# A change to a kernel

A Trainium2 kernel in Tile. Each change is traced through the code before it is run; then its result is given, and at the end why.

## The inputs

From the reference program:

~~~python
D_MODEL = 2048
BATCH = 1
SEQ = 128
DEPTH = 4
DEC_BATCH = 1
DEC_SEQ = 256
PAST_LEN = 128
GRID_W = 64
N_MIXERS = 3
HEAD_DIM = 128
EPS = 1e-6
NEG_INF = -1e30
ROPE_THETA = 10000.0
WIN_HEADS = D_MODEL // HEAD_DIM
WIN_KV_HEADS = WIN_HEADS // 4
WIN_WIDTH = WIN_HEADS * HEAD_DIM
WIN_KV_WIDTH = WIN_KV_HEADS * HEAD_DIM
WINDOW = 128
BLOCK = 128
NAT_HEADS = D_MODEL // HEAD_DIM
NAT_WIDTH = NAT_HEADS * HEAD_DIM
NAT_ROWS = 8
NAT_COLS = 16
NAT_QCOLS = 16
NAT_KCOLS = NAT_QCOLS + NAT_COLS
GMLP_WIDTH = 2 * D_MODEL
GMLP_GROUPS = 16
CHUNK = 128
kernel_name = 'hybrid_diffusion_prefix_step'
_drawn_inputs = setup_inputs
def setup_inputs(seed: int = 0) -> dict:
    key = jax.random.key(seed)
    ks = iter(jax.random.split(key, 32))
    nrm = lambda shape: jax.random.normal(next(ks), shape, jnp.float32)
    n_win, n_nat, n_gm = _n_of_kind(0), _n_of_kind(1), _n_of_kind(2)
    d = D_MODEL
    return {
        'x_prompt': nrm((BATCH, SEQ, d)),
        'x_sample': nrm((DEC_BATCH, DEC_SEQ, d)),
        'cache_win_k': nrm((DEC_BATCH, n_win, PAST_LEN, WIN_KV_HEADS, HEAD_DIM)),
        'cache_win_v': nrm((DEC_BATCH, n_win, PAST_LEN, WIN_KV_HEADS, HEAD_DIM)),
        'cache_nat_k': nrm((DEC_BATCH, n_nat, PAST_LEN, NAT_HEADS, HEAD_DIM)),
        'cache_nat_v': nrm((DEC_BATCH, n_nat, PAST_LEN, NAT_HEADS, HEAD_DIM)),
        'c': nrm((DEC_BATCH, d)),
        'c_ctx': nrm((d,)),
        'norm_g': 1.0 + 0.02 * nrm((DEPTH, d)),
        'w_ada': nrm((DEPTH, d, 3 * d)) * (0.2 * d ** -0.5),
        'b_ada': 0.02 * nrm((DEPTH, 3 * d)),
        'win_w_in': nrm((n_win, d, 2 * WIN_WIDTH + 2 * WIN_KV_WIDTH)) * d ** -0.5,
        'win_q_norm': 1.0 + 0.02 * nrm((n_win, HEAD_DIM)),
        'win_k_norm': 1.0 + 0.02 * nrm((n_win, HEAD_DIM)),
        'win_sink': nrm((n_win, WIN_HEADS)),
        'win_w_out': nrm((n_win, WIN_WIDTH, d)) * WIN_WIDTH ** -0.5,
        'nat_w_in': nrm((n_nat, d, 4 * NAT_WIDTH)) * d ** -0.5,
        'nat_q_norm': 1.0 + 0.02 * nrm((n_nat, HEAD_DIM)),
        'nat_k_norm': 1.0 + 0.02 * nrm((n_nat, HEAD_DIM)),
        'nat_rel_bias': 0.5 * nrm((n_nat, NAT_HEADS, 2 * NAT_ROWS - 1, 2 * NAT_COLS - 1)),
        'nat_w_out': nrm((n_nat, NAT_WIDTH, d)) * NAT_WIDTH ** -0.5,
        'gmlp_w_in': nrm((n_gm, d, 3 * GMLP_WIDTH)) * d ** -0.5,
        'gmlp_ln_g': 1.0 + 0.02 * nrm((n_gm, GMLP_WIDTH)),
        'gmlp_ln_b': 0.02 * nrm((n_gm, GMLP_WIDTH)),
        'gmlp_w_s': nrm((n_gm, GMLP_GROUPS, CHUNK, CHUNK)) * CHUNK ** -0.5,
        'gmlp_b_s': 1.0 + 0.02 * nrm((n_gm, GMLP_GROUPS, CHUNK)),
        'gmlp_w_out': nrm((n_gm, GMLP_WIDTH, d)) * GMLP_WIDTH ** -0.5,
    }
def setup_inputs(seed=0):
    import zlib
    import numpy as np
    out = dict(_drawn_inputs(seed))
    spreads = {}
    factors = {'cache_win_k': 8.0,
     'cache_win_v': 8.0,
     'cache_nat_k': 8.0,
     'cache_nat_v': 8.0,
     'norm_g': 2.816,
     'win_q_norm': 8.0,
     'win_k_norm': 2.699,
     'win_sink': 64.0,
     'win_w_out': 3.019,
     'nat_q_norm': 8.0,
     'nat_k_norm': 2.992,
     'nat_rel_bias': 8.0,
     'nat_w_out': 4.09,
     'gmlp_ln_g': 8.0,
     'gmlp_ln_b': 8.0,
     'gmlp_b_s': 8.0}
    for name, (base, spread) in spreads.items():
        noise = np.random.default_rng([zlib.crc32(name.encode()), seed]).standard_normal(out[name].shape)
        drawn = base * np.exp(spread * noise) if base else spread * noise
        out[name] = __import__('jax').numpy.asarray(drawn.astype(out[name].dtype))
    for name, factor in factors.items():
        out[name] = (out[name] * factor).astype(out[name].dtype)
    return out
~~~

## The kernel

This version passes the check below. Parts that the changes do not touch are left out, as marked.

~~~python
from itertools import chain
import concourse.bass as bass
import concourse.tile as tile
from concourse import mybir
from concourse.masks import make_identity
F32 = mybir.dt.float32
F32R = mybir.dt.float32r
BF16 = mybir.dt.bfloat16
AF = mybir.ActivationFunctionType
ALU = mybir.AluOpType
AX = mybir.AxisListType
P = 128
T = 384
D = 2048
EPS = 1e-6
NEG = -1e30
NR, NH, NL = 4, 3, 3
ADA_SLACK = 1.2
HEAD_GAP = (3, 4, 4, 3)
WO_AT = (5, 10)
MAIN_CP = (2, 3)
R_AT = (1, 3, 5, 6, 8, 9, 11, 12)
TAIL = 2
PE_ADA = {1: (4, 5, 6, 7), 2: (6, 7), 3: (6, 7)}
CUT = (4, 7, 10)
RD, PD = 5, 2
NPAIR, NXP = 9, 4
def _bcast(ap, axis, n):
    a = [list(x) for x in ap.ap]
    a.insert(axis, [0, n])
    return bass.AP(ap.tensor, ap.offset, a)
class _Eng:
    def __init__(self, rec, name):
        self._r, self._n = rec, name
    def __getattr__(self, op):
        def f(*a, **k):
            self._r.ops.append((self._n, op, a, k))
        return f
class Rec:
    def __init__(self, nc):
        self.real, self.ops = nc, []
        for e in ("tensor", "vector", "scalar", "gpsimd", "sync"):
            setattr(self, e, _Eng(self, e))
    def emit(self):
        for e, op, a, k in self.ops:
            getattr(getattr(self.real, e), op)(*a, **k)
class Net:
    def __init__(self, tc, pool, psum, dram, a):
        self.tc, self.nc, self.a = tc, Rec(tc.nc), a
        self.pe_t = self.dve_t = self.act_t = self.slot_t = 0.0
        self.lr = {}
        def t(name, cols, dt=F32):
            return pool.tile([P, cols], dt, name=name, tag=name)
        self.pool, self.seq = pool, 0
        self.hH, self.hL = t("hH", 16 * T, F32R), t("hL", 16 * T, F32R)
        self.pm, self.px = list(range(NPAIR)), []
        self.xt = [None] * NXP
        self.raw = [t(f"raw{i}", 1024) for i in range(NR)]
        self.H = [t(f"H{i}", 1024, F32R) for i in range(NH)]
        self.L = [t(f"L{i}", 1024, F32R) for i in range(NL)]
        self.araw = [None, None]
        self.cbc = t("cbc", 2048)
        self.qT = t("qT", 2 * T, F32R)
        self.aux = t("aux", 1536)
        self.junk = t("junk", 1024, BF16)
        self.ident = t("ident", P)
        self.identR = t("identR", P, F32R)
        self.ones = t("ones", P)
        self.mask = t("mask", 256, F32R)
        self.sel = t("sel", 4)
        self.spad = t("spad", 64)
        self.sT = t("sT", 32)
        self.normg = t("normg", 64)
        self.bada = t("bada", 192)
        self.sink = t("sink", 32)
        self.gk, self.gq = t("gk", P), t("gq", P)
        self.ada = [t(f"ada{i}", 96) for i in range(2)]
        self.accA = t("accA", 32)
        self.Av = [t(f"Av{i}", 32) for i in range(2)]
        self.st = [t(f"st{i}", 12) for i in range(6)]
        self.st_i = 0
        self.sm = [t(f"sm{i}", 24) for i in range(2)]
        self.cqs = [t(f"cq{i}", 12) for i in range(4)]
        self.c12 = t("c12", 12)
        self.bn = t("bn", 3 * 8 * 6)
        self.mv = t("mv", 6)
        self.bk = [psum.tile([P, 512], F32, name=f"bk{i}", tag=f"bk{i}") for i in range(8)]
        self.srow = dram.tile([2, D], F32, name="srow", tag="srow")
        self.xs = dram.tile([P, 16 * T], F32, name="xs", tag="xs")
        self.misc = []
        self.headq, self.heads, self.head_gap = [], [], 99
        self.heads_done = 0
        self.convq, self.conv_limit, self.conv_done, self.burst = [], 0, 0, 1
        self.ada_half, self.ada_wait, self.ada_hold = -1, 0, False
        self.units, self.uw, self.ua, self.ur, self.nd, self.pos = [], 0, 0, 0, 0, 0
        self.r_done = self.r_bank = None
    @staticmethod
    def _n(ap):
        n = 1
        for s in ap.shape[1:]:
            n *= s
        return n
    def dma(self, out, in_):
        self.nc.sync.dma_start(out, in_)
    def _v(self, cost):
        self.dve_t = max(self.dve_t, self.slot_t) + cost
    def mm(self, out, lhsT, rhs, start, stop, **kw):
        self.pe_t += max(self._n(rhs) * (4 if rhs.dtype == F32 else 1), 128) / 2400 + 0.003
        self.nc.tensor.matmul(out, lhsT, rhs, start=start, stop=stop, **kw)
    def mm3(self, out, aH, aL, bH, bL, start, stop):
        self.mm(out, aH, bH, start, False)
        self.mm(out, aH, bL, False, False)
        self.mm(out, aL, bH, False, stop)
    def trR(self, out, in_):
        self.pe_t += 0.057
        self.nc.tensor.transpose(out.bitcast(F32R), in_, self.identR)
    def vtt(self, out, in0, in1, op):
        self._v(self._n(out) / 960 + 0.07)
        self.nc.vector.tensor_tensor(out=out, in0=in0, in1=in1, op=op)
    def vts(self, out, in0, s1, s2, op0, op1=None):
        self._v(self._n(out) / 1920 + 0.13)
        if op1 is None:
            self.nc.vector.tensor_scalar(out=out, in0=in0, scalar1=s1, scalar2=None, op0=op0)
        else:
            self.nc.vector.tensor_scalar(out=out, in0=in0, scalar1=s1, scalar2=s2, op0=op0, op1=op1)
    def vstt(self, out, in0, s, in1, op0, op1):
        self._v(self._n(out) / 960 + 0.13)
        self.nc.vector.scalar_tensor_tensor(out=out, in0=in0, scalar=s, in1=in1, op0=op0, op1=op1)
    def vttr(self, out, in0, in1, op0, op1, scalar, acc):
        self._v(self._n(out) / 960 + 0.13)
        self.nc.vector.tensor_tensor_reduce(out=out, in0=in0, in1=in1, op0=op0, op1=op1, scale=1.0,
                                            scalar=scalar, accum_out=acc)
    def vcopy(self, out, in_):
        self._v(self._n(out) / 960 + 0.07)
        self.nc.vector.tensor_copy(out, in_)
    def vmax(self, out, in_):
        self._v(self._n(in_) / 960 + 0.07)
        self.nc.vector.tensor_reduce(out=out, in_=in_, op=ALU.max, axis=AX.X)
    def act(self, out, in_, f=AF.Copy, **kw):
        self.act_t = max(self.act_t, self.slot_t) + self._n(in_) / 1190 + (0.25 if kw else 0.1)
        self.nc.scalar.activation(out, in_, f, **kw)
    def ev(self, out, in_):
        if self.act_t <= self.dve_t:
            self.act(out, in_)
        else:
            self.vcopy(out, in_)
    def split(self, h, l, src):
        self.act(h, src)
        self.vtt(l, src, h.bitcast(F32), ALU.subtract)
    def pow(self, out, in_):
        n = self._n(out)
        self.nc.gpsimd.tensor_tensor(out=out, in0=in_, in1=self.c12[:, :n], op=ALU.pow)
    def new(self, tag, cols, dt=F32):
        self.seq += 1
        return self.pool.tile([P, cols], dt, name=f"{tag}_{self.seq}", tag=tag)
    def palloc(self, pref="m", dt=F32):
        for p in ((self.px, self.pm) if pref == "x" else (self.pm, self.px)):
            if p:
                i = p.pop(0)
                return i, self.new(f"pair{i}", 1536, dt)
        raise RuntimeError("no pair free")
    def prel(self, pr):
        i = pr[0]
        (self.pm if i < NPAIR else self.px).append(i)
    def scratch(self):
        a, b, c, d = (self.new(n, 896) for n in ("Pt", "PH", "PTH", "PLT"))
        self.S, self.rbc = d[:, :T], d[:, T:2 * T]
        self.sqs, self.diag = (b[:, :T], c[:, 512:896]), b[:, T:2 * T]
        self.htmp = [a[:, :T], a[:, T:2 * T], b[:, :T]]
        self.arow = c[:, :256]
    def xc(self, b):
        return self.xt[b // 4][:, b % 4 * T:(b % 4 + 1) * T]
    def stat(self):
        self.st_i = (self.st_i + 1) % len(self.st)
        return self.st[self.st_i]
    def gbank(self):
        self.g_i = (self.g_i + 1) % len(self.gl)
        if self.gl[self.g_i] == self.r_bank:
            self.g_i = (self.g_i + 1) % len(self.gl)
        return self.bk[self.gl[self.g_i]]
    def abank(self):
        self.a_i = (self.a_i + 1) % len(self.al)
        return self.bk[self.al[self.a_i]]
    def banks(self, g, a):
        self.gl, self.al, self.g_i, self.a_i = g, a, -1, -1
    def start_stream(self, units):
        self.units = units
        self.idx, cnt = [], {"w": 0, "a": 0}
        for k, _ in units:
            k = "a" if k == "a" else "w"
            self.idx.append(cnt[k])
            cnt[k] += 1
        self.at = {q: [i for i, (k, _) in enumerate(units) if k == q] for q in "war"}
        self.freed, self.a_used = [False] * cnt["w"], 0
        self.at_a, self.a_last = {}, {}
        self.prepped = 0
    def a_place(self, n):
        if n < 64:
            n = n % 12
            return (f"pair{n}", 1536) if n < 8 else (("araw0", "araw1", "ck", "cv")[n - 8], 1024)
        n %= 11
        return (f"pair{n}", 1536) if n < 9 else (("ck", "cv")[n - 9], 1024)
    def slot(self, i):
        return self.at_a[i][:, :1024] if self.units[i][0] == "a" else self.raw[self.idx[i] % NR]
    def dma_upto(self, n):
        while self.nd <= n and self.nd < len(self.units):
            k, m = self.units[self.nd][0], self.idx[self.nd]
            if k != "a" and m >= NR and not self.freed[m - NR]:
                break
            if k == "a":
                tag, cols = self.a_place(m)
                if self.a_last.get(tag, -1) >= self.a_used:
                    break
                self.a_last[tag] = m
                self.at_a[self.nd] = self.new(tag, cols)
            self.dma(self.slot(self.nd), self.units[self.nd][1])
            self.nd += 1
    def prep(self, upto):
        while self.prepped <= upto and self.prepped < len(self.at["w"]):
            j = self.at["w"][self.prepped]
            if self.nd <= j:
                self.dma_upto(j)
            if self.nd <= j:
                return
            w = self.prepped
            self.split(self.H[w % NH], self.L[w % NL], self.slot(j))
            self.lr[w] = self.dve_t
            self.freed[self.idx[j]] = True
            self.prepped += 1
    def ahead(self, w):
        ws = self.at["w"]
        self.dma_upto(ws[min(w + RD, len(ws) - 1)])
    def take(self, pd=PD):
        w = self.uw
        self.uw += 1
        self.pos = self.at["w"][w] + 1
        self.slot_t = self.pe_t
        self.ahead(w)
        self.prep(w + pd)
        assert self.prepped > w
        self.ahead(w)
        self.pe_t = max(self.pe_t, self.lr[w])
        return self.H[w % NH], self.L[w % NL]
    def take_raw(self, k):
        n = self.ua if k == "a" else self.ur
        i = self.at[k][n]
        self.ahead(self.prepped - 1)
        self.dma_upto(i)
        assert self.nd > i
        if k == "a":
            self.ua += 1
        else:
            self.ur += 1
        return i, self.slot(i)
    def raw_done(self, i):
        if self.units[i][0] == "a":
            self.a_used += 1
        else:
            self.freed[self.idx[i]] = True
    def bg(self):
        self.step_r()
        self.step_heads()
        if max(self.dve_t, self.act_t) < self.pe_t + 2:
            self.step_misc()
        self.step_conv()
        self.step_ada()
    def step_misc(self):
        for g in list(self.misc):
            try:
                next(g)
            except StopIteration:
                self.misc.remove(g)
    def spawn(self, g):
        try:
            next(g)
        except StopIteration:
            return
        self.misc.append(g)
    def step_heads(self):
        self.head_gap += 1
        for g in list(self.heads):
            try:
                next(g)
            except StopIteration:
                self.heads.remove(g)
                self.heads_done += 1
        if self.headq and self.head_gap >= HEAD_GAP[self.ada_layer] and self.headq[0][0]():
            g = self.headq.pop(0)[1]()
            next(g)
            self.heads.append(g)
            self.head_gap = 0
    def step_conv(self, burst=0):
        n, burst = 0, burst or self.burst
        while self.convq and n < burst and self.conv_done < self.conv_limit:
            ready, src = self.convq[0]
            if not ready():
                return
            self.convq.pop(0)
            c = self.conv_done % 16
            self.split(self.hH[:, c * T:(c + 1) * T], self.hL[:, c * T:(c + 1) * T], src())
            self.conv_done += 1
            n += 1
    def force(self, what, cond):
        n = 0
        while not cond():
            n += 1
            assert n < 400, what
            self.step_heads()
            self.step_misc()
            if what == "conv":
                self.step_conv(8)
    @staticmethod
    def dve_chunks(l):
        return 16 - 2 * len(PE_ADA[l]) - (2 * len(MAIN_CP) if l == 1 else 0)
    def ada_plan(self):
        self.aseq = []
        segs = [(0, 2)] + [(l, p) for l in (1, 2, 3) for p in range(3)]
        for s, (l, p) in enumerate(segs):
            if p == 2:
                nbs = [32 + c for c in range(16)]
            else:
                nbs = [part * 16 + c for c in range(8 * p, 8 * p + 8) for part in range(2) if c < self.dve_chunks(l)]
            for n, half in enumerate((0, 1) if s % 2 == 0 else (1, 0)):
                self.aseq += [(l, p, nb, i, half, n) for i, nb in enumerate(nbs)]
        self.ada_at = self.ada_dma = 0
    def ada_fetch(self):
        while self.ada_dma < min(self.ada_at + 2, len(self.aseq)):
            l, _, nb, _, half, _ = self.aseq[self.ada_dma]
            self.araw[self.ada_dma % 2] = self.new(f"araw{self.ada_dma % 2}", 1024)
            self.dma(self.araw[self.ada_dma % 2], self.a["w_adaT"][l, nb, half])
            self.ada_dma += 1
    def ada_one(self):
        l, p, nb, i, half, second = self.aseq[self.ada_at]
        if half != self.ada_half:
            self.ada_half = half
            for cond in range(2):
                self.dma(self.cbc[:, cond * 1024:(cond + 1) * 1024],
                         self.srow[cond:cond + 1, half * 1024:(half + 1) * 1024].to_broadcast([P, 1024]))
            self.ada_wait = 1
            return
        r = self.araw[self.ada_at % 2]
        for cond in range(2):
# ... lines 343 to 345 left out
            else:
                init, out = self.bada[:, l * 48 + nb:l * 48 + nb + 1], acc
            self.vttr(self.junk, r, self.cbc[:, cond * 1024:(cond + 1) * 1024], ALU.mult, ALU.add, init, out)
        self.ada_at += 1
    def step_ada(self):
        if self.ada_at >= len(self.aseq) or self.ada_hold:
            return
        self.ada_fetch()
        if self.ada_wait > 0:
            self.ada_wait -= 1
            return
        l, p = self.aseq[self.ada_at][:2]
        if l > self.ada_layer + 1 or (self.ada_layer == 0 and (l, p) == (1, 2)):
            return
        if self.dve_t + 2.4 <= self.pe_t + ADA_SLACK:
            self.ada_one()
    def ada_need(self, l, p):
        while self.ada_at < len(self.aseq) and self.aseq[self.ada_at][:2] <= (l, p):
            self.ada_fetch()
            self.ada_one()
    def mod(self, l, p, cond, c):
        col = cond * 48 + p * 16 + c
        return self.ada[l % 2][:, col:col + 1]
    def make_A(self, l, c0=0, n=16):
        ada = self.ada[l % 2].rearrange("p (c m) -> p c m", c=2)
        av = self.Av[l % 2].rearrange("p (c m) -> p c m", c=2)
        g = _bcast(self.normg[:, l * 16 + c0:l * 16 + c0 + n], 1, 2)
        self.vstt(av[:, :, c0:c0 + n], ada[:, :, 16 + c0:16 + c0 + n], 1.0, g, ALU.add, ALU.mult)
    def setup(self):
        nc, a = self.nc, self.a
        self.scratch()
        craw, th = self.arow[:, :32], self.arow[:, 32:64]
        self.dma(craw, a["cT"])
        for i in range(NXP):
            self.xt[i] = self.new(f"pair{NPAIR + i}", 1536)
            self.dma(self.xt[i], a["xT"][:, i * 1536:(i + 1) * 1536])
        self.dma_upto(10)
        nc.scalar.dma_start(self.sel, a["sel"])
        self.act(th, craw, AF.Tanh, scale=0.5)
        make_identity(nc.real, self.ident)
        nc.vector.memset(self.ones, 1.0)
        nc.vector.memset(self.c12, -0.5)
        self.vstt(th, th, 1.0, craw, ALU.add, ALU.mult)
        self.vts(self.sT, th, 0.5, None, ALU.mult)
        self.pad_s()
        nc.scalar.dma_start(self.normg, a["normg"])
        nc.scalar.dma_start(self.bada, a["bada"])
    def pad_s(self):
        self.nc.vector.memset(self.spad, 0.0)
        self.vcopy(self.spad.rearrange("p (k m) -> p k m", m=32)[:, :, 0:2],
                   self.sT[:, :4].rearrange("p (k m) -> p k m", m=2))
    def setup2(self, step):
        crow, rtmp = self.cbc, self.aux
        if step == 0:
            self.dma(crow[0:2, :], self.a["crow"])
            self.dma(self.sink, bass.AP(self.a["sink"].tensor, 0, [[0, P], [1, 32]]))
            self.act(self.identR, self.ident)
        elif step < 3:
            r = crow[0:2, (step - 1) * 1024:step * 1024]
            self.act(rtmp[0:2, :1024], r, AF.Tanh, scale=0.5)
            self.vstt(rtmp[0:2, :1024], rtmp[0:2, :1024], 1.0, r, ALU.add, ALU.mult)
            self.vts(r, rtmp[0:2, :1024], 0.5, None, ALU.mult)
        elif step == 3:
            self.dma(self.srow, crow[0:2, :])
    def ssq(self, b, last):
        if b == 0:
            self.act(self.S, self.xc(b), AF.Square)
        else:
            self.sq = self.sqs[b % 2]
            self.act(self.sq, self.xc(b), AF.Square)
            if not last:
                self.vtt(self.S, self.S, self.sq, ALU.add)
    def rstd1(self, bank):
        st, st2 = self.stat(), self.stat()
        for n, src in enumerate((self.S, self.sq)):
            for t in range(3):
                self.mm(bank[:, t:t + 1], src[:, t * P:(t + 1) * P], self.ones[:, 0:1], n + t == 0, n + t == 3,
                        skip_group_check=True)
        self.vts(st[:, :3], bank[:, :3], 1.0 / D, EPS, ALU.mult, ALU.add)
        self.pow(st2[:, :3], st[:, :3])
        self.rst = st2
    def rstd2(self, bank):
        for t in range(3):
            d = self.diag[:, t * P:(t + 1) * P]
            self.vts(d, self.ident, self.rst[:, t:t + 1], None, ALU.mult)
            self.mm(bank[:, t * P:(t + 1) * P], self.ones, d, t == 0, t == 2, skip_group_check=True)
        self.act(self.rbc, bank[:, :T])
        self.rbank = bank
    def h_step(self, l, c, p):
        if c is not None:
            tmp = self.htmp[c % 3]
            self.vtt(tmp, self.xc(c), self.rbc if c > 1 else self.rbank[:, :T], ALU.mult)
            av = self.Av[l % 2]
            parts = [(lo, hi, av[:, k * 16 + c:k * 16 + c + 1], self.mod(l, 0, k, c)) for k, lo, hi in ((0, 0, P), (1, P, T))]
            if c % 2 == 0:
                for lo, hi, s, b in parts:
                    self.vts(tmp[:, lo:hi], tmp[:, lo:hi], s, b, ALU.mult, ALU.add)
        if p is not None:
            h = self.hH[:, p * T:(p + 1) * T]
            self.act(h, self.htmp[p % 3])
        if c is not None and c % 2:
            for lo, hi, s, b in parts:
                self.act(tmp[:, lo:hi], tmp[:, lo:hi], AF.Identity, scale=s, bias=b)
        if p is not None:
            self.vtt(self.hL[:, p * T:(p + 1) * T], self.htmp[p % 3], h.bitcast(F32), ALU.subtract)
    def h_ahead(self, l, load=None):
        self.ada_hold = True
        def step(c):
            if c == 8 and self.dve_chunks(l) > 8:
                self.ada_need(l, 1)
                self.make_A(l, 8, self.dve_chunks(l) - 8)
            if c <= 16:
                self.h_step(l, c if c < 16 else None, c - 1 if c else None)
        for c in range(3):
            step(c)
        def pre(j):
            if j in (1, 3):
                self.outs(j // 2)
            if j == 3 and load:
                load()
            step(2 * j + 3)
            step(2 * j + 4)
            if j == 6:
                self.ada_hold = False
            if j == 7:
                self.px = list(range(NPAIR, NPAIR + NXP))
        return pre
    def a_unit(self, bank, H, L, c0, start, stop):
        for j in range(8):
            c = c0 + j
            hh, hl = self.hH[:, c * T:(c + 1) * T], self.hL[:, c * T:(c + 1) * T]
            w = slice(j * P, (j + 1) * P)
            self.mm(bank[:, :T], H[:, w], hh, start and j == 0, False)
            self.mm(bank[:, :T], H[:, w], hl, False, False)
            self.mm(bank[:, :T], L[:, w], hh, False, stop and j == 7)
    def b_unit(self, bk3, H, L, k):
        for j in range(2):
            c = 2 * k + j
            w = slice(j * 512, (j + 1) * 512)
            for t in range(3):
                o = c * T + t * P
                self.mm3(bk3[t], self.hH[:, o:o + P], self.hL[:, o:o + P], H[:, w], L[:, w], c == 0, c == 15)
    def a_blocks(self, n, last=False):
        banks = [self.gbank() for _ in range(n)]
        for p in range(2):
            for i in range(n):
                H, L = self.take()
                self.a_unit(banks[i], H, L, p * 8, p == 0, p == 1)
                if p == 0:
                    if last and i == n - 1:
                        self.conv_limit, self.burst = 8, 4
                    self.bg()
                else:
                    yield banks[i]
    def b_block(self, pre=None):
        bk3 = [self.gbank() for _ in range(3)]
        for k in range(8):
            H, L = self.take()
            if pre:
                pre(k)
            self.b_unit(bk3, H, L, k)
            if k < 7:
                self.bg()
        return bk3
    def x_load(self, l, b):
        i = NPAIR + b // 4
        if b % 4 == 0:
            self.force("xpair", lambda: i in self.px)
            self.px.remove(i)
            self.xt[b // 4] = self.new(f"pair{i}", 1536)
        src = self.a["xT"] if l == 0 else self.xs
        self.dma(self.xc(b), src[:, b * T:(b + 1) * T])
    def w_out(self, l, parts, pairs):
        last = l == 3
        lag = []
        def store(b):
            self.dma((self.a["y"] if last else self.xs)[:, b * T:(b + 1) * T], self.xc(b))
        def flush():
            for b in lag:
                if b < 15 or last:
                    store(b)
                if not last:
                    self.ssq(b, b == 15)
            lag.clear()
        banks = self.bk[4:6]
        def units(n0, n1):
            for n in range(n0, n1):
                c, u = divmod(n, 8)
                self.pe_ada_unit(banks[c], u, *self.take_raw("a"))
                if n == 7:
                    self.act(self.arow, banks[0][:, :256])
        for b in range(3):
            self.x_load(l, b)
        for p in range(parts):
            self.force("conv", lambda: self.conv_done >= 8 * p + 8)
            self.burst = 1
            if p == parts - 1:
                for i in pairs:
                    self.prel(i)
                assert len(self.pm) == NPAIR, self.pm
                self.scratch()
            for b in range(16):
                H, L = self.take()
                if p == 0 and b < 13:
                    self.x_load(l, b + 3)
                flush()
                bank = self.gbank()
                self.a_unit(bank, H, L, (p % 2) * 8, True, True)
                for cond, lo, hi in ((0, 0, P), (1, P, T)):
                    xs = self.xc(b)[:, lo:hi]
                    self.vstt(xs, bank[:, lo:hi], self.mod(l, 2, cond, b), xs, ALU.mult, ALU.add)
                if p == parts - 1:
                    lag.append(b)
                if p == parts - 1 and b >= 12:
                    self.ada_hold = True
                if b < 15 or p < parts - 1:
                    self.bg()
                if p == parts - 1 and not last:
                    if b == 14:
                        units(0, CUT[0])
                    for n, cp in enumerate(PE_ADA[l + 1][:-2]):
                        if b == WO_AT[n]:
                            self.pe_ada_mm(self.bk[5])
                        elif b == WO_AT[n] + 1:
                            self.pe_ada_out(l + 1, cp, self.bk[5])
            self.conv_limit = max(self.conv_limit, 8 * p + 24)
        flush()
        if not last:
# ... lines 574 to 579 left out
            def outs(c):
                self.pe_ada_out(l + 1, PE_ADA[l + 1][c - 2], banks[c])
                if c == 0:
                    self.act(self.arow, banks[1][:, :256])
            self.outs = outs
    def squares(self, pr, st, lo, hi):
        for i in range(lo, hi):
            self.act(self.junk[:, :P], pr[:, i * P:(i + 1) * P], AF.Square, accum_out=st[:, i:i + 1])
    def rope(self, X, C, S):
        ti = self.palloc("x")
        tmp = ti[1][:, :512]
        xv = X.rearrange("p (h a b f) -> p h a b f", h=4, a=2, b=2)
        tv = tmp.rearrange("p (h a b f) -> p h a b f", h=4, a=2, b=2)
        sv = S.rearrange("p (a b f) -> p a b f", a=2, b=2)
        for b in range(2):
            self.vtt(tv[:, :, :, b, :], xv[:, :, :, 1 - b, :], _bcast(sv[:, :, b, :], 1, 4), ALU.mult)
        x3 = X.rearrange("p (h d) -> p h d", h=4)
        self.vtt(x3, x3, _bcast(C, 1, 4), ALU.mult)
        self.vtt(X, X, tmp, ALU.add)
        self.prel(ti)
    def evac3(self, bk3, pr):
        for t in range(3):
            self.act(pr[:, t * 512:(t + 1) * 512], bk3[t])
    def k_gen(self, kind, li, grp, pi):
# ... lines 604 to 613 left out
        for t in range(3):
# ... lines 615 to 618 left out
            else:
                X = pr[:, t * 512:(t + 1) * 512]
# ... lines 621 to 631 left out
        hi, lo = self.palloc("x", F32R), self.palloc("x", F32R)
# ... lines 633 to 667 left out
        lo, hi, ri = self.palloc("m", F32R), self.palloc("m", F32R), self.palloc("x")
# ... lines 669 to 673 left out
        def gen():
            self.split(H[:, :512], L[:, :512], raw)
            grp["v"] = (hi, lo)
            yield
            dst = self.a["new_nat_v"] if kind == "nat" else self.a["new_win_v"][li]
            n = grp["n"] * 512 if kind == "nat" else 0
            self.dma(dst[:, n:n + 512], raw)
            self.prel(ri)
# ... lines 682 to 702 left out
        hi, lo = self.palloc("x", F32R), self.palloc("x" if grp["n"] < 3 else "m", F32R)
# ... lines 704 to 760 left out
        for t, lo, hi, src in seg:
# ... lines 762 to 774 left out
        for t, lo, hi, _ in seg:
# ... lines 776 to 792 left out
        bank = self.abank()
# ... lines 794 to 807 left out
    def bias_load(self, h):
        rb = self.a["relb"]
        bt = self.aux[:, (h % 2) * 768:(h % 2) * 768 + 768].rearrange("p (t k) -> p t k", t=2)
        for t in range(2):
            for r in range(2):
                rq = 2 * t + r
                self.dma(bt[64 * r:64 * r + 64, t, :256], rb[h, :, (7 - rq) * 64:(11 - rq) * 64])
    def z_blocks(self, h, n=1, last=False):
        for bank in self.a_blocks(n, last):
            if h % 4 == 0:
                self.zp.append(self.palloc())
            z = self.zz(h)
            self.act(z, bank[:, :T], AF.Tanh, scale=0.5)
            self.vstt(z, z, 1.0, bank[:, :T], ALU.add, ALU.mult)
            h += 1
            self.zdone = h
            self.bg()
    def zz(self, h):
        return self.zp[h // 4][1][:, (h % 4) * T:(h % 4 + 1) * T]
# ... lines 827 to 862 left out
    def tables(self, kind):
        t = self.tb[1]
        self.act(self.mask, t[:, 512:768])
        if kind == "win":
            for i in range(4):
                v = self.aux[:, i * 256:(i + 1) * 256].rearrange("p (t d) -> p t d", t=2)
                self.vtt(v, v, _bcast(t[:, i * P:(i + 1) * P], 1, 2), ALU.mult)
        self.prel(self.tb)
    def attn_layer(self, l, kind, li):
# ... lines 872 to 874 left out
        def kb(bk3, grp):
            pi = self.palloc("x")
            self.evac3(bk3, pi[1])
            self.spawn(self.k_gen(kind, li, grp, pi))
        def qb(bk3, grp):
            self.px.sort()
            pi = self.palloc("x")
            self.evac3(bk3, pi[1])
            self.spawn(self.q_gen(kind, li, grp, pi))
        def queue(grp, kvg):
            for i in range(4):
                h = grp["n"] * 4 + i
                def ready(h=h):
                    ok = "q" in grp and "k" in kvg and "v" in kvg and self.zdone >= h + (l == 3)
                    if ok and "cache" not in kvg:
                        if "asked" not in kvg and self.heads_done == h:
                            kvg["asked"] = True
                            self.spawn(self.cache_gen(kind, li if kind == "win" else h // 4, kvg))
                        return False
                    return ok
                self.headq.append((ready, lambda h=h: self.head(kind, li, h, grp, kvg, self.zz)))
        def load():
            self.tables_load(kind, li)
        grps = [{"n": g, "cq": self.cqs[g]} for g in range(4)]
# ... lines 899 to 955 left out
        def loads(nb):
            self.dma(lng, bass.AP(a["lng"].tensor, nb * 512, [[0, P], [1, 512]]))
            self.dma(lnb, bass.AP(a["lnb"].tensor, nb * 512, [[0, P], [1, 512]]))
        def loads2(nb):
            self.dma(wsb, a["wsT"][:, nb * 256:(nb + 1) * 256])
            self.dma(bsb, bass.AP(a["bs"].tensor, nb * 256, [[0, P], [1, 256]]))
# ... lines 962 to 978 left out
        def norm_gen(nb):
            pr = vp[nb][1]
            for t in range(3):
                v = pr[:, t * 512:(t + 1) * 512]
                self.vts(v, v, self.mv[:, 2 * t:2 * t + 1], st2[:, t:t + 1], ALU.subtract, ALU.mult)
                self.vtt(v, v, lng, ALU.mult)
                self.vtt(v, v, lnb, ALU.add)
                yield
            if nb < 7:
                loads(nb + 1)
# ... lines 989 to 1033 left out
    def pe_ada_unit(self, bank, u, i, r):
        pad = self.spad.rearrange("p (k m) -> p k m", k=2)
        for j in range(2):
            kc = 2 * u + j
            w = self.sT[:, 2 * kc:2 * kc + 2] if u else pad[:, j, :]
            for part in range(2):
                g = 2 * j + part
                self.pe_t -= 0.32
                self.mm(bank[32 * g:32 * g + (2 if u else 32), :256], w, r[:, j * 512 + part * 256:j * 512 + part * 256 + 256],
                        u == 0, u == 7, tile_position=(0, 32 * g))
        self.raw_done(i)
    def pe_ada_mm(self, bank, between=None):
        for u in range(8):
            self.pe_ada_unit(bank, u, *self.take_raw("a"))
            if between:
                between(u)
        self.act(self.arow, bank[:, :256])
    def pe_ada_out(self, l, cp, small):
        for k in range(2):
            self.mm(small[:, 256 + k * 4:260 + k * 4], self.arow[:, k * P:(k + 1) * P], self.sel, True, True)
        out = self.ada[l % 2].rearrange("p (c a k) -> p c a k", c=2, a=3)[:, :, 0:2, 2 * cp:2 * cp + 2]
        bb = self.bada[:, l * 48:l * 48 + 48].rearrange("p (a k) -> p a k", a=3)[:, 0:2, 2 * cp:2 * cp + 2]
        for cond in range(2):
            self.vtt(out[:, cond], small[:, 256:264].rearrange("p (k a c) -> p c a k", c=2, a=2)[:, cond], bb, ALU.add)
        self.make_A(l, 2 * cp, 2)
# ... lines 1059 to 1077 left out
    def startup(self):
        kb, vb, sb = self.bk[0:3], self.bk[3:6], self.bk[6:8]
# ... lines 1080 to 1083 left out
        def groups(cp):
            for bk3 in (kb, vb):
                H, L = self.take(0)
                for j in range(2):
                    c = 2 * cp + j
                    w = slice(j * 512, (j + 1) * 512)
                    for t in range(3):
                        o = c * T + t * P
                        self.mm3(bk3[t], self.hH[:, o:o + P], self.hL[:, o:o + P], H[:, w], L[:, w], c == 0, c == 15)
                        yield
        def gate(cp, banks):
            H, L = self.take(0)
# ... lines 1096 to 1108 left out
        def steps(it, n=16):
            for _ in range(n):
                next(it, None)
# ... lines 1112 to 1157 left out
    def gate_gen(self):
        for h in range(4):
            z, pi = self.zz(h), self.palloc("x")
            th = pi[1][:, :T]
            self.act(th, z, AF.Tanh, scale=0.5)
            self.vstt(z, th, 1.0, z, ALU.add, ALU.mult)
            self.prel(pi)
            self.zdone = h + 1
            yield
    def plan(self):
        a, u = self.a, []
        self.r_cps, late, ends = list(MAIN_CP), [], []
# ... lines 1170 to 1185 left out
        for l in range(4):
            if l in (0, 3):
                li = l // 3
                B = lambda nb: [a["win_B"][li, nb, k] for k in range(8)]
# ... lines 1190 to 1211 left out
            elif l == 1:
                B = lambda nb: [a["nat_B"][nb, k] for k in range(8)]
# ... lines 1214 to 1226 left out
        for end, t in reversed(list(zip(ends, late))):
# ... lines 1228 to 1245 left out
def _tileA(w):
    k, n = w.shape
    return w.reshape(k // 1024, 8, P, n // P, P).transpose(0, 3, 2, 1, 4).reshape(k // 1024, n // P, P, 1024)
def _tileB(w):
    k, n = w.shape
    return w.reshape(k // 256, 2, P, n // 512, 512).transpose(3, 0, 2, 1, 4).reshape(n // 512, k // 256, P, 1024)
def _arrays(inp):
# ... lines 1253 to 1284 left out
    C = np.stack([cos, cos], axis=2).reshape(2, P, P)
    S = np.stack([-sin, sin], axis=2).reshape(2, P, P)
# ... lines 1287 to 1317 left out
_OUTS = {"y": (P, 16 * T), "new_win_k": (2, P, 512), "new_win_v": (2, P, 512),
         "new_nat_k": (P, 2048), "new_nat_v": (P, 2048)}
def build(shapes):
    import concourse.bacc as bacc
    nc = bacc.Bacc("TRN2", target_bir_lowering=False, num_devices=1, dynamic_dma_scratch_size=1024)
    a = {}
    for n, s in shapes.items():
        a[n] = nc.dram_tensor("i_" + n, s, F32, kind="ExternalInput").ap()
    for n, s in _OUTS.items():
        a[n] = nc.dram_tensor("o_" + n, s, F32, kind="ExternalOutput").ap()
    with tile.TileContext(nc) as tc:
        with tc.tile_pool(name="sb", bufs=1) as pool, \
                tc.tile_pool(name="ps", bufs=1, space=bass.MemoryType.PSUM) as psum, \
                tc.tile_pool(name="dr", bufs=1, space=bass.MemoryType.DRAM) as dram, \
                tc.manual_schedule():
            net = Net(tc, pool, psum, dram, a)
            net.run()
            net.nc.emit()
    return nc, net
def kernel(**inputs):
    from concourse.bass_utils import run_bass_kernel_spmd
    arrays = _arrays(inputs)
    nc, _ = build({n: v.shape for n, v in arrays.items()})
    r = run_bass_kernel_spmd(nc, [{"i_" + n: v for n, v in arrays.items()}], core_ids=[0]).results[0]
    y = r["o_y"].reshape(P, 16, T).transpose(1, 0, 2).reshape(D, T).T
    return (y[None, :P].copy(), y[None, P:].copy(),
            r["o_new_win_k"].transpose(0, 1, 2).reshape(1, 2, P, 4, P),
            r["o_new_win_v"].reshape(1, 2, P, 4, P),
            r["o_new_nat_k"].reshape(1, 1, P, 16, P),
            r["o_new_nat_v"].reshape(1, 1, P, 16, P))
~~~

## The check

Each version is built for the chip and then run in the instruction-level simulator with its race detector on. The run must end, and the outputs must be finite and agree with the reference within bounds. A version can fail by a data race, a semaphore race, a deadlock, NaN or inf, wrong values, a read of memory that it has not written, or a refusal by the build. The simulator fills memory that was never written with NaN and refuses most reads of bytes that still belong to an earlier tile. Tile gives a tile its slot at its first write; tiles of one tag take their slots in the order in which the code first writes them, while other ready work may be reordered; a deadlock over slots is found when the kernel is built.

## Change 1, to the kernel above

~~~diff
--- before.py
+++ after.py
@@ -1,3 +1,5 @@
+import heapq
+import re
 from itertools import chain
 import concourse.bass as bass
 import concourse.tile as tile
@@ -33,16 +35,218 @@
     def __init__(self, rec, name):
         self._r, self._n = rec, name
     def __getattr__(self, op):
-        def f(*a, **k):
-            self._r.ops.append((self._n, op, a, k))
-        return f
+        return lambda *a, **k: self._r.add(self._n, op, a, k)
 class Rec:
+    GRAIN = 8
+    OUTS = ("out", "accum_out")
     def __init__(self, nc):
-        self.real, self.ops = nc, []
+        self.real, self.ops, self.bytes = nc, [], {}
         for e in ("tensor", "vector", "scalar", "gpsimd", "sync"):
             setattr(self, e, _Eng(self, e))
+        self.wr, self.rd, self.bank = {}, {}, {}
+    @staticmethod
+    def span(ap):
+        if not hasattr(ap, "tensor"):
+            ap = ap[:, :]
+        name = re.match(r"[A-Za-z]+\d*", ap.tensor.name).group()
+        p = [[int(v) for v in x] for x in ap.ap]
+        if name in ("i", "o"):
+            return None
+        if name in ("xs", "srow"):
+            return name, 0, 8
+        lo = int(ap.offset) % max(p[0][0], 1)
+        hi = lo + sum(s * (n - 1) for s, n in p[1:] if s > 0) + 1
+        return name, lo, hi
+    @staticmethod
+    def cols(ap):
+        n = 1
+        for s in ap.shape[1:]:
+            n *= s
+        return n
+    def cost(self, e, op, a, k):
+        n = self.cols(a[0] if a else k["out"])
+        if e == "tensor":
+            if op == "transpose":
+                d = 84 if a[0].dtype == F32R else 109
+            elif "tile_position" in k:
+                d = 128
+            elif a[2].dtype == F32R:
+                d = max((n + 32) / 2.4, 112)
+            else:
+                d = max(4 * (n + 16) / 2.4, 224)
+            return d, d + 190
+        if e == "vector":
+            if op == "tensor_tensor_reduce":
+                return n / 0.96 + 250, n / 0.96 + 330
+            if op in ("tensor_tensor", "tensor_copy", "bn_stats", "tensor_reduce"):
+                m = self.cols(k.get("in_", a[1] if len(a) > 1 else None)) if op == "tensor_reduce" else 512 if op == "bn_stats" else n
+                d = m / 0.96 + 72
+            elif op == "scalar_tensor_tensor":
+                d = n / 0.96 + (129 if hasattr(k["scalar"], "ap") else 70)
+            elif op == "tensor_scalar":
+                d = n / 1.92 + 190
+            else:
+                d = n / 0.96 + 90
+            return d, d + 90
+        if e == "scalar":
+            if op == "dma_start":
+                return 400, 2600
+            d = n / 1.2 + 97 + (75 if hasattr(k.get("scale"), "ap") or hasattr(k.get("bias"), "ap") else 0)
+            d += 95 if "accum_out" in k else 0
+            return d, d + 115
+        if e == "gpsimd":
+            return 650 + 140 * n, 750 + 140 * n
+        return 330, 2100
+    def dma_bytes(self, a):
+        n = 1
+        for s in a[0].shape:
+            n *= s
+        return n * 4
+    def add(self, e, op, a, k):
+        i = len(self.ops)
+        w = [k[x] for x in self.OUTS if x in k] + ([a[0]] if a else [])
+        r = [v for x, v in k.items() if x not in self.OUTS] + list(a[1:])
+        w = [self.span(x) for x in w]
+        r = [self.span(x) for x in r if hasattr(x, "ap") or hasattr(x, "tensor")]
+        data, order = set(), set()
+        G = self.GRAIN
+        for s in r:
+            if s:
+                for g in range(s[1] // G, (s[2] - 1) // G + 1):
+                    x = self.wr.get((s[0], g))
+                    if x is not None:
+                        data.add(x)
+        for s in w:
+            if s:
+                for g in range(s[1] // G, (s[2] - 1) // G + 1):
+                    x = self.wr.get((s[0], g))
+                    if x is not None:
+                        (order if self.ops[x][0] == e == "tensor" else data).add(x)
+                    for x in self.rd.get((s[0], g), ()):
+                        (order if self.ops[x][0] == e else data).add(x)
+                if s[0][:2] == "bk" and e == "tensor":
+                    x = self.bank.get(s[0])
+                    if x is not None:
+                        order.add(x)
+                    self.bank[s[0]] = i
+        self.ops.append((e, op, a, k))
+        for s in r:
+            if s:
+                for g in range(s[1] // G, (s[2] - 1) // G + 1):
+                    self.rd.setdefault((s[0], g), []).append(i)
+        for s in w:
+            if s:
+                for g in range(s[1] // G, (s[2] - 1) // G + 1):
+                    self.wr[s[0], g] = i
+                    self.rd[s[0], g] = []
+        if not hasattr(self, "dep"):
+            self.dep, self.dur, self.lat, self.eng, self.load = [], [], [], [], []
+        order -= data
+        self.dep.append([(x, True) for x in data] + [(x, False) for x in order])
+        d, l = self.cost(e, op, a, k)
+        self.dur.append(d)
+        self.lat.append(l)
+        self.eng.append("tensor vector scalar gpsimd sync".split().index(e))
+        self.load.append(self.dma_bytes(a) / 395.0 if op == "dma_start" else 0)
+    SEM = 45
+    def ready_at(self, i, start, done):
+        t = 0.0
+        for x, data in self.dep[i]:
+            v = done[x] + (self.SEM if self.eng[x] != self.eng[i] else 35) if data else start[x] + 1
+            if v > t:
+                t = v
+        return t
+    def in_order(self):
+        n = len(self.ops)
+        free, dma = [0.0] * 5, 0.0
+        start, done = [0.0] * n, [0.0] * n
+        for i in range(n):
+            e = self.eng[i]
+            t = max(free[e], self.ready_at(i, start, done))
+            start[i] = t
+            free[e] = t + self.dur[i]
+            if self.load[i]:
+                dma = max(dma, t + 700) + self.load[i]
+                done[i] = max(dma + 1300, t + self.lat[i])
+            else:
+                done[i] = t + self.lat[i]
+        return start, done
+    def due(self, start):
+        n = len(self.ops)
+        late = [1e12] * n
+        for i in range(n - 1, -1, -1):
+            if self.eng[i] == 0:
+                late[i] = start[i]
+            for x, data in self.dep[i]:
+                v = late[i] - (self.lat[x] + self.load[x] + self.SEM if data else 0)
+                if v < late[x]:
+                    late[x] = v
+        return late
+    MARGIN = 250
+    def schedule(self, late):
+        n = len(self.ops)
+        succ, left = [[] for _ in range(n)], [0] * n
+        for i in range(n):
+            left[i] = len(self.dep[i])
+            for x, _ in self.dep[i]:
+                succ[x].append(i)
+        start, done = [0.0] * n, [0.0] * n
+        free, dma = [0.0] * 5, 0.0
+        wait, ready = [[] for _ in range(5)], [[] for _ in range(5)]
+        key = [float(i) if self.eng[i] == 0 else late[i] for i in range(n)]
+        for i in range(n):
+            if not left[i]:
+                heapq.heappush(wait[self.eng[i]], (0.0, i))
+        count = 0
+        while count < n:
+            best, be = None, None
+            for e in range(5):
+                if ready[e]:
+                    t = free[e]
+                elif wait[e]:
+                    t = max(free[e], wait[e][0][0])
+                else:
+                    continue
+                if best is None or t < best:
+                    best, be = t, e
+            e, t = be, best
+            while wait[e] and wait[e][0][0] <= t:
+                i = heapq.heappop(wait[e])[1]
+                heapq.heappush(ready[e], (key[i], i))
+            i = ready[e][0][1]
+            if e in (1, 2) and wait[e]:
+                end, hold = t + self.dur[i], None
+                for est, j in wait[e]:
+                    if est < end and late[j] < end and late[j] < late[i] and (hold is None or est < hold):
+                        hold = est
+                if hold is not None:
+                    free[e] = hold
+                    continue
+            heapq.heappop(ready[e])
+            start[i] = t
+            free[e] = t + self.dur[i]
+            if self.load[i]:
+                dma = max(dma, t + 700) + self.load[i]
+                done[i] = max(dma + 1300, t + self.lat[i])
+            else:
+                done[i] = t + self.lat[i]
+            count += 1
+            for s in succ[i]:
+                left[s] -= 1
+                if not left[s]:
+                    r = self.ready_at(s, start, done)
+                    if self.eng[s] == 0 and any(self.eng[x] and d for x, d in self.dep[s]):
+                        r += self.MARGIN
+                    heapq.heappush(wait[self.eng[s]], (r, s))
+        return start, done
+    def order(self, passes=3):
+        start, done = self.in_order()
+        for _ in range(passes):
+            start, done = self.schedule(self.due(start))
+        return sorted(range(len(self.ops)), key=lambda i: (start[i], i))
     def emit(self):
-        for e, op, a, k in self.ops:
+        for i in self.order():
+            e, op, a, k = self.ops[i]
             getattr(getattr(self.real, e), op)(*a, **k)
 class Net:
     def __init__(self, tc, pool, psum, dram, a):
~~~

### Trace

1. The diff, hunk by hunk.
- Hunk 1: imports `heapq` and `re`.
- Hunk 2: `_Eng` now calls `Rec.add` instead of appending.
- `span`, `add`: a dependency map keyed by a regex of the tensor name and 8-element column grains, in `wr`, `rd`, `bank`. All SBUF tags, `bk0`..`bk7`, `xs`, `srow`.
- `cost`, `dma_bytes`, `in_order`, `due`, `schedule`, `order`: a list scheduler.
- `emit`: instructions reach the builder sorted by `(start[i], i)` and no longer in recorded order. No instruction, shape, pool or semaphore is added.

2. What emission order decides. Tile derives its dependencies from the order in which instructions are traced, and the kernel is under `tc.manual_schedule()`. Semaphores therefore follow the new order. A missing edge in `dep` would show as a changed dataflow or a slot problem, not as an unordered access. The question is whether every recorded hazard survives the sort.

3. Does the sort respect the edges? `ready_at` gives `done[x] + SEM` or `done[x] + 35` for a data edge and `start[x] + 1` for an order edge. `done[x] >= start[x]`, since every latency in `cost` is positive. An op enters `wait` with that time and is popped only under `wait[e][0][0] <= t`. Each successor thus starts strictly after its predecessor, and the sorted list is topological.

4. Does `schedule` end? The hold branch sets `free[e] = hold`. All entries with `est <= t` were popped just before, so `hold > t`, and the next visit to that engine pops entry j. Progress is certain.

5. Keys. `[A-Za-z]+\d*` on `pair3_57` gives `pair3`, `araw0_12` gives `araw0`, `Pt_4` gives `Pt`, `ck_9` gives `ck`, `H0` and `hH` stay distinct, `c12` stays `c12`. Successive tiles of one tag share a key, as they share one slot with `bufs=1`. `i_xT` gives `i` and `o_y` gives `o`, both untracked. Inputs are only read. The printed output stores (`store(b)`, `dst[:, n:n + 512]`) go to disjoint columns and are not read back. This assumes `ap.tensor.name` starts with the name passed to `pool.tile`; the Trainium skill does not say.

6. Span arithmetic. For `xc(5)`: `xt[1][:, 384:768]`, pattern `[[1536,128],[1,384]]`, lo 384, hi 768, grains 48..95. For `bt[64:128, 1, :256]` with h odd: offset 64·1536 + 768 + 384, modulo 1536 gives 1152, hi 1408. Partitions are ignored, which only adds edges. `_bcast` dims have step 0 and are skipped by `if s > 0`. `F32R` and `F32` are both 4 bytes, so `h.bitcast(F32)` keeps its columns. `xs` and `srow` collapse to one grain, so every `store` and `x_load` keeps recorded order.

7. Are writes and reads classified correctly? `dma_start(out, in_)`, `matmul(out, lhsT, rhs)`, `tensor_copy(out, in_)`, `activation(out, in_, f)` and `memset(tile, v)` have the output at `a[0]`. The keyword forms use `out=` and `accum_out=`. `scale`, `bias`, `scalar1`, `scalar2` and `scalar` are picked up as reads through `hasattr(x, "ap")`. In-place ops such as `vstt(xs, bank, mod, xs)` look up `wr` and `rd` before updating them. `make_identity(nc.real, self.ident)` bypasses `Rec` and is traced before every emitted op, as before, so its readers come later.

8. PSUM groups. The Trainium skill, PSUM — Partial Sum Buffer, states that a first matmul clears the written-bits of the whole bank on the quadrants it writes, so matmul order within a bank matters beyond columns. `self.bank[s[0]]` chains every TensorE write of a bank in recorded order. In `rstd1` the six matmuls (columns 0,1,2,0,1,2, start only at `n + t == 0`) stay in sequence. In `pe_ada_out` the start matmuls at columns 256..263 of `bk5` follow the eight units in that bank. Evacuations are edges through `wr`, and the next group's write waits through `rd`. The bits see the same history per bank.

9. Tile generations: the edges are per grain, while Tile hands over a slot per tile. A new tile of a tag gets the slot at its first write, and with one buffer that needs every accessor of the previous tile to finish. `add` links the first write of the new tile only to old accesses of the same columns. Is there a pair of generations with different columns?
- `gate_gen`: `th = pi[1][:, :T]` first writes columns 0..383 of a pair from `px`.
- `rope`: first write `tv[:, :, :, 0, :]` within columns 0..511.
- `evac3`: first write `pr[:, 0:512]` on ScalarE, while the earlier tile of that pair was used over 0..1535.
- `x_load`: `b % 4 == 0` creates the tile and loads columns 0..383 only.
- `dma_upto`: an "a" unit writes 0..1023 of a 1536-column pair.
- `scratch()`: new `Pt`, `PH`, `PTH`, `PLT` with first writes in sub-ranges such as `S = d[:, :T]`.

10. Follow one case. `xt[0]` on tag `pair9` holds `xc(0..3)`. In `h_ahead` these are read by `vtt(tmp, xc(c), …)` on VectorE. The next `pair9` tile comes from `palloc("x")` after `j == 7`, and its first write covers at most 0..511 in the printed users. It has edges to readers of `xc(0)` and `xc(1)`, none to the reader of `xc(3)` at 1152..1535. Here many steps lie between them, so an inversion is unlikely.

11. Closer cases. `prel` returns a pair at once, and `px` has only 4 entries, so reuse follows within a few ops. DMAs have no input edge: `key` is `late[i]`, and a load into a fresh pair is ready as soon as the overlapping grains are free. It is hoisted as early as the queue allows. An "a" load into `pair{n}` ignores old accesses in 1024..1535; `x_load(l, 0)` ignores 384..1535. Ops whose results feed no matmul, such as the `new_nat_v` store of `raw` and the last layer's `store(b)` DMAs, have `late = 1e12` or inherit a deadline only through overlapping grains, so they sink. A sunk access of the old tile on `sync`, emitted behind the new tile's first write on `sync`, is a cycle: the write needs the release, the release needs the later instruction. The same holds on ScalarE and VectorE, whose queues the PSUM page calls strict FIFO, and where `schedule` reorders freely by `late`.

12. How would such an inversion show? By the stated rule the slot is given at the first write and a deadlock over slots is found at build. Reordering first writes of two tiles of a tag is the same case. The simulator's stale-tile refusal would come only after a build that succeeds.

13. The column ranges in `k_gen`, `q_gen`, `head`, `cache_gen`, `v_block` and `gmlp_layer` are left out, and the start times come from the cost model, so no single inversion can be shown by hand.

14. Weighing. Value hazards, PSUM order and termination close in steps 3 to 8. What stays open is the whole-tile edge that `add` never records, over a large number of tag handovers with partial first writes and three passes of aggressive hoisting. One inversion on a single queue, as in step 11, suffices, and it is met at build, ahead of any simulated read. The forecast is a deadlock over slots; a read of another tile's bytes and a pass are the alternatives.

Verdict before the run: it deadlocks (chance of passing: 30 in 100).

### Result

The version deadlocked.

~~~text
DeadlockException: Deadlock detected!
Tile pair11_79_205 (needed by I-2075, InstActivation from kernel.py::250) is waiting for a slot of tag 'pair11' of pool 'sb' (bufs=1); all of that tag's slots are held by pair11_99_225.
If the tiles on a line above must be live at the same time, raise bufs= for their tag or give some of them another tag.
  line 1544, in kernel: nc, _ = build({n: v.shape for n, v in arrays.items()})
  line 1532, in build: with tile.TileContext(nc) as tc:
~~~

## Trying a fix

Step 9 found it: `add` records no whole-tile edge between generations. `pair11_99` holds the only slot of tag `pair11` (`bufs=1`) while I-2075, an activation, still needs the earlier `pair11_79`. A repair can put every access of a generation behind all accesses of the previous one.

~~~diff
--- before.py
+++ after.py
@@ -44,5 +44,5 @@
         for e in ("tensor", "vector", "scalar", "gpsimd", "sync"):
             setattr(self, e, _Eng(self, e))
-        self.wr, self.rd, self.bank = {}, {}, {}
+        self.wr, self.rd, self.bank, self.gen = {}, {}, {}, {}
     @staticmethod
     def span(ap):
@@ -54,8 +54,8 @@
             return None
         if name in ("xs", "srow"):
-            return name, 0, 8
+            return name, 0, 8, name
         lo = int(ap.offset) % max(p[0][0], 1)
         hi = lo + sum(s * (n - 1) for s, n in p[1:] if s > 0) + 1
-        return name, lo, hi
+        return name, lo, hi, re.match(r"[A-Za-z]+\d*(_\d+)?", ap.tensor.name).group()
     @staticmethod
     def cols(ap):
@@ -130,4 +130,14 @@
                         order.add(x)
                     self.bank[s[0]] = i
+        for s in w + r:
+            if s:
+                g = self.gen.get(s[0])
+                if g is None or g[0] != s[3]:
+                    if g:
+                        data |= g[2] - {i}
+                    self.gen[s[0]] = (s[3], i, {i})
+                elif g[1] != i:
+                    order.add(g[1])
+                    g[2].add(i)
         self.ops.append((e, op, a, k))
         for s in r:
~~~

The first recorded access of each generation now follows every access of the one before, and its later accesses follow that first one. The sort keeps these edges, so slot handovers keep recorded order. Edges only point backward, so no cycle arises. The risks are a tensor name that does not tell generations apart, and a second fault, such as a read that the filter in `add` misses, which the deadlock hid. A pass is more likely than not. Chance of passing: 72 in 100.

The patched version passed the check.

The pass confirms that ordering whole generations removes the deadlock and that no second fault stops the check; it does not show which access pair swapped, and the patched version was not run on a chip. The patch cures the fault. It costs no overlap between successive tiles of one tag, since with `bufs=1` Tile allows none, on disjoint columns either. Within a tile it also holds every later access behind the first recorded one, which is more order than the slot rule asks for. The rest of the scheduler stays. No printed line shows another place to mend.

## Why change 1 failed

The rule that decides the case comes from the check's statement: a tile takes its tag's slot at its first write. Tile frees that slot only after all accessors of the tile, so with `bufs=1` two tiles of a tag may not interleave, even on different columns. In the passing kernel `emit` walked `self.ops` in recorded order, which kept the tiles of each tag in sequence.

On a chip. The build stops while the instructions are being ordered, so no program exists and nothing reaches a chip.

The trace in hindsight. The forecast was right. Step 9 decided it: edges per grain, slots per tile. Step 12 named the reported form, swapped first writes of one tag.

Step 11 is false in "DMAs have no input edge": `x_load` for `l > 0` reads `xs` and the `cbc` loads in `ada_one` read `srow`, both tracked; only loads from `i_` tensors lack one. Step 6 overstates that every `store` and `x_load` keeps recorded order: two reads of `xs` get no edge between them, `x_load` at `l == 0` reads the untracked `xT`, and the last layer stores to the untracked `y`. The worked cycle of step 11 on `sync` is not the reported one, where an activation waits.

The message bears on step 5's doubt: the reported tile names begin with the given name. The pass of the patched version, which tells generations apart by `ap.tensor.name`, supports the same reading. The message also shows that an inversion occurs, which step 13 left open because of left-out column ranges and cost-model times. The tag is one of the four `px` pairs that step 11 suspected.

To carry over. When a change reorders emitted instructions by its own dependency map, check the tiles of a single-buffer tag as whole tiles and not column by column. No access of the old tile may come to stand behind work that waits for its slot. Ordering every access of the new tile after every access of the old one is enough.
